# A change to a kernel

A Trainium2 kernel in raw Bass. Each change is traced through the code before it is run; then its result is given, and at the end why.

## The inputs

From the reference program:

~~~python
D_MODEL = 1024
BATCH = 1
SEQ = 512
DEPTH = 1
RWKV_HEADS = 8
RWKV_HEAD_DIM = 64
RWKV_DIM = RWKV_HEADS * RWKV_HEAD_DIM
RWKV_W_LORA = 64
RWKV_A_LORA = 64
RWKV_G_LORA = 128
RWKV_GN_EPS = 64e-5
MLA_HEADS = 8
MLA_Q_LORA = 256
MLA_KV_LORA = 128
MLA_NOPE_DIM = 64
MLA_ROPE_DIM = 32
MLA_V_DIM = 64
MLA_DIM = MLA_HEADS * MLA_V_DIM
ROPE_BASE = 10000.0
DIFF_HEADS = 4
DIFF_QK_DIM = 64
DIFF_V_DIM = 2 * DIFF_QK_DIM
DIFF_DIM = DIFF_HEADS * DIFF_V_DIM
REL_BUCKETS = 32
REL_MAX_DISTANCE = 128
D_FF = 2816
CONV_WIDTH = 3
N_BRANCHES = 3
Q_BLOCK = 128
NORM_EPS = 1e-6
RWKV_COLS = 3 * RWKV_DIM + RWKV_W_LORA + RWKV_A_LORA + RWKV_G_LORA
MLA_COLS = MLA_Q_LORA + MLA_KV_LORA + MLA_ROPE_DIM
DIFF_COLS = 2 * (DIFF_HEADS * 2 * DIFF_QK_DIM) + DIFF_DIM
GATE_COLS = N_BRANCHES * D_MODEL
IN_COLS = RWKV_COLS + MLA_COLS + DIFF_COLS + GATE_COLS
IN_SPLITS = (RWKV_COLS, RWKV_COLS + MLA_COLS, RWKV_COLS + MLA_COLS + DIFF_COLS)
DEPTH_2 = 2
HEAD_DIM = 64
NSA_HEADS = 8
def setup_inputs(seed=0):
    out = dict(first_inputs(seed))
    for name, value in second_inputs(seed + 1).items():
        if name != "x":
            out[name + "_2"] = value
    return out
def setup_inputs(seed=0):
    import zlib
    import numpy as np
    out = dict(_drawn_inputs(seed))
    spreads = {}
    factors = {'b_gate': 2.701,
     'rwkv_w2': 42.75,
     'rwkv_a0': 5.14,
     'rwkv_k_k': 21.028,
     'rwkv_k_a': 3.632,
     'rwkv_ln_w': 15.892,
     'rwkv_ln_b': 42.897,
     'mla_q_norm': 8.0,
     'mla_kv_norm': 8.0,
     'diff_subln': 12.096,
     'ffn_conv_b': 12.802,
     'cmp_pe_2': 8.0,
     'gm_ln_g_2': 4.086,
     'gm_ln_b_2': 4.77,
     'gm_bs_2': 3.224,
     'norm_ffn': 5.568}
    for name, (base, spread) in spreads.items():
        noise = np.random.default_rng([zlib.crc32(name.encode()), seed]).standard_normal(out[name].shape)
        drawn = base * np.exp(spread * noise) if base else spread * noise
        out[name] = jnp.asarray(drawn.astype(out[name].dtype))
    for name, factor in factors.items():
        out[name] = (out[name] * factor).astype(out[name].dtype)
    return out
~~~

## The kernel

This version passes the check below. Parts that the changes do not touch are left out, as marked.

~~~python
import itertools
import math
from contextlib import ExitStack
import numpy as np
import concourse.bass as bass
from concourse import mybir
F32 = mybir.dt.float32
F32R = mybir.dt.float32r
BF16 = mybir.dt.bfloat16
I32 = mybir.dt.int32
ALU = mybir.AluOpType
ACT = mybir.ActivationFunctionType
AX = mybir.AxisListType.X
MUL, ADD, SUB, MAX = ALU.mult, ALU.add, ALU.subtract, ALU.max
T = 512
D = 1024
# ... lines 17 to 70 left out
    at, off = 0, {}
# ... lines 72 to 86 left out
AHEAD = (2, 3, 6, 7)
# ... lines 88 to 96 left out
        self.at = {}
# ... lines 98 to 121 left out
        self.points.at[point] = (self.engine_sem, self.points.value[self.engine_sem])
    def wait_ge(self, *point):
        if self.points.known is not None:
            self.reached(*self.points.known[point])
    def own(self):
        self.reached(self.engine_sem, self.points.value[self.engine_sem])
# ... lines 128 to 131 left out
def fe(cols, name, idx, kt, rows=None):
    return [(name, idx, c128(k * 128) if rows is None else rows[k * 128:(k + 1) * 128], cols) for k in range(kt)]
def finish(steps):
    for _ in steps:
        pass
def chained(*gens):
    for g in gens:
        yield from g
        yield
def weave(main, side, pace=(1,)):
    for _, n in zip(main, itertools.cycle(pace)):
        for _ in range(n):
            next(side, None)
        yield
    for _ in side:
        yield
# ... lines 148 to 155 left out
def pipeline(n, stages, offsets):
    for step in range(n + max(offsets)):
        for f, o in zip(stages, offsets):
            if 0 <= step - o < n:
                f(step - o)
        yield
# ... lines 162 to 172 left out
class Memory:
    def __init__(self, nc, ctx, tag):
        self.nc = nc
        self.at = 16512
# ... lines 177 to 187 left out
        self.X = self.tiles("X", 8)
        self.HH, self.HL = self.tiles("HH", 8, F32R), self.tiles("HL", 8, F32R)
        self.nrm_at = self.at
        self.nrm = self.tiles("nrm", 6)
# ... lines 192 to 204 left out
        self.rkv, self.rs, self.S, self.U = [], [], [], []
        for i in range(2):
            self.rkv.append([(t if i and n != "rr" else r)(f"{n}{i}", 512) for n in ("rr", "rk", "rv")])
            self.rs.append({n: r(f"{n}{i}", 512) for n in RWKV})
            self.rs[i].update({n: self.rs[i][of] for n, of in ALSO.items()})
            self.S.append(r(f"S{i}", 64))
# ... lines 211 to 224 stand in the diff
        self.MH, self.ML = self.tiles("MH", 3, F32R, self.nrm_at), self.tiles("ML", 3, F32R, self.nrm_at + 3 * t4)
        assert r.at[0] <= top - 4 * 1280 * 4
        r = self.room(self.base + 12 * t4)
# ... lines 228 to 236 left out
        lo, hi = self.room(self.base), self.room(self.base + 8 * t4)
# ... lines 238 to 261 left out
        self.cP, self.gates = [c[:, 128 * g:128 * g + 128] for g in range(2)], c[:, 256:352]
# ... lines 263 to 269 left out
        self.tmp = [t[:, part(h)] for t in self.nrm[3:6] for h in range(2)]
        self.ps = [ctx.enter_context(nc.psum_tensor(f"ps{i}_{tag}", [128, T], F32))[:, :] for i in range(8)]
    def sb(self, name, cols, dt=F32, at=None):
        off = self.at if at is None else at
        size = cols * (2 if dt == BF16 else 4)
        if at is None:
            self.at += (size + 63) // 64 * 64
        return self.nc.alloc_sbuf_tensor_at(name, [128, cols], dt, offset=off).ap()
# ... lines 278 to 286 left out
        take.at = end
# ... lines 288 to 295 left out
    def C(self, name, a=0, b=None):
        at, n = self.koff[name]
        return self.kc[:, at + a:at + (n if b is None else b)]
    def V(self, name, i):
        at, n = self.voff[name]
        assert i < n
        return self.vec[:, at + i:at + i + 1]
    def Vs_(self, name):
        at, n = self.voff[name]
# ... lines 305 to 307 left out
        self.at = 0
    def pad(self):
        self.at = (self.at + 7) // 8 * 8
def drawn(gen, side, n):
    for _ in gen:
        for _ in range(n):
            next(side, None)
    for _ in range(n):
        next(side, None)
def part(h):
    return slice(256 * h, 256 * h + 256)
# ... lines 319 to 324 left out
class Pe:
# ... lines 326 to 329 left out
        self.turn, self.holds = {}, {}
    def bank(self, key, ring):
        i = self.turn[ring] = self.turn.get(ring, -1) + 1
        return self.claim(key, ring[i % len(ring)])
    def claim(self, key, b):
        if b in self.holds:
            self.w.wait_ge("free", self.holds[b])
        self.holds[b] = key
        self.banks[key] = b
        return self.m.ps[b]
    def mm(self, out, lhsT, rhs, start, stop, *points):
        i = self.e.matmul(out, lhsT, rhs, start=start, stop=stop, skip_group_check=True)
        if points:
            i.then_inc(*self.w.done(*points))
    def weights(self, spec):
# ... lines 345 to 349 left out
        cols = slice(j * 128, j * 128 + 128)
# ... lines 351 to 357 left out
    def linear(self, key, specs, hi, lo, ready, ring):
        out = self.bank(key, ring)
        n = len(specs)
        for i, s in enumerate(specs):
            wh, wl, used = self.weights(s)
            if ready:
                self.w.wait_ge(*ready[i])
            self.mm(out, wh, hi[i], i == 0, False)
            self.mm(out, wh, lo[i], False, False)
            end = [key] if i == n - 1 else []
            self.mm(out, wl, hi[i], False, i == n - 1, *end, *used)
            if i % 2 and not end:
                yield
    def three_linear(self, keys, specs, hi, lo, norm, ring):
        at = (self.turn.get(ring, -1) + 1) % len(ring)
        order = sorted(ring[at:] + ring[:at], key=lambda b: b == self.late)[:3]
        self.turn[ring] = ring.index(order[2])
# ... lines 375 to 416 left out
    def wide(self, key, specs, hi, lo, ready, ring, n=512):
        out = [self.bank(key + (tb,), ring) for tb in range(4)]
        for i, (name, idx, rows, cols) in enumerate(specs):
# ... lines 420 to 434 left out
    def sums(self, key, i, n, sq, ring=(7,)):
        if i == 0:
            self.sum_bank = self.bank(("sums", key), ring)
        self.w.wait_ge("sq", key, i)
        self.mm(self.sum_bank, self.m.C("ones"), sq[i % 2], i == 0, i == n - 1, ("sums", key, i), *([("sums", key)] if i == n - 1 else []))
# ... lines 440 to 485 left out
    def early(self):
        m = self.m
        base = 1792
        cols = [c128(base + i * 128) for i in range(3)] + [np.tile(np.arange(base + 384, base + 416), 4)]
        keys = [("cq", i) for i in range(3)] + [("kr",)]
        for key, c in zip(keys + [("dqk", i) for i in range(4)], cols + [c128(base + 416 + i * 128) for i in range(4)]):
# ... lines 492 to 506 left out
    def rwkv_front(self, st, q, fill):
# ... lines 508 to 510 left out
        ring, yb = ((2, 3), (4,)) if st == 0 else ((5, 6), (7,))
# ... lines 512 to 545 left out
        def side():
# ... lines 547 to 559 left out
            w.wait_ge(q, "scaled")
# ... lines 561 to 565 left out
        def inverse():
            for n in (2, 4, 8, 16, 32):
                b = self.bank((q, "NX", n), ring)
                w.wait_ge(q, "NTm", n)
                w.wait_ge(q, "X", n)
# ... lines 571 to 593 left out
    def rwkv_scan(self, st, q):
        m, w, s, S, U = self.m, self.w, self.m.rs[st], self.m.S[st], self.m.U[st]
        rr = m.rkv[st][0]
        ring, yb = ((2, 3), (4,)) if st == 0 else ((5, 6), (7,))
        y = self.bank((q, "Y"), yb)
        w.wait_ge(q, "W1T out")
        both = [pairs_of(p) for p in range(2)]
# ... lines 601 to 621 left out
    def rwkv_end(self, st, q):
        m, w, s = self.m, self.w, self.m.rs[st]
        ring, yb = ((2, 3), (4,)) if st == 0 else ((5, 6), (7,))
# ... lines 625 to 638 left out
    def rel_bias(self):
        m, w = self.m, self.w
        yield
# ... lines 642 to 647 stand in the diff
            cols = slice(128 * s, 128 * s + 128)
            self.mm(out[:, 0:n], m.Rh[:, cols], m.msk[g % 4][:, 0:n], s == 0, False)
            self.mm(out[:, 0:n], m.Rl[:, cols], m.msk[g % 4][:, 0:n], False, s == 7, ("mask used", g), *([("bias", g // 8)] if s == 7 else []))
# ... lines 651 to 656 left out
    def turned(self, b, P, nk, point, rows=128):
        for kt in range(nk):
            t = self.e.transpose(b[0:rows, kt * 128:(kt + 1) * 128], P[:, kt * 128:kt * 128 + rows], self.m.C("ident"))
            if kt == nk - 1:
                t.then_inc(*self.w.done(point))
    def rope(self, key, perm, x, n, ring):
        b = self.bank(("rope", key), ring)
        self.w.wait_ge("rope x", key)
        self.mm(b[:, 0:n], self.m.C(perm), x[:, 0:n], True, True, ("rope", key))
    def diff(self):
        m, w = self.m, self.w
        base = 1792 + 416
        dense = (0, 1, 2, 3)
# ... lines 670 to 676 left out
        def scores(n):
            h, i = divmod(n, 4)
            banks = [self.bank(("dS", n, mp), dense) for mp in range(2)]
            for mp in range(2):
                r = pairs_of(mp)
                self.causal(banks[mp], i, m.dq[h][r, :], m.dk[h][r, :])
# ... lines 683 to 689 stand in the diff
            h, i = divmod(n, 4)
            if i == 0:
                self.do = self.bank(("dO", h), (6, 7))
            w.wait_ge("dv out")
            w.wait_ge("dPT", n)
            PT = m.dPT[n % 4]
# ... lines 696 to 718 stand in the diff
        qr = [("lo", "q", i) for i in range(2)]
        for t2 in range(2):
            cols = np.concatenate([np.arange(h * 96 + 64, h * 96 + 96) for h in range(4 * t2, 4 * t2 + 4)])
            finish(self.linear(("qr", t2), fe(cols, "mla_w_uq", (0,), 2), m.MH, m.ML, qr, dense))
        for t4 in range(4):
            cols = np.concatenate([np.arange(h * 96, h * 96 + 64) for h in (2 * t4, 2 * t4 + 1)])
# ... lines 725 to 727 left out
        for t4 in range(4):
            cols = np.concatenate([np.arange(h * 128, h * 128 + 64) for h in (2 * t4, 2 * t4 + 1)])
# ... lines 730 to 735 left out
        def scores(k):
# ... lines 737 to 746 left out
        def turn(n):
# ... lines 748 to 750 left out
        def values(k):
# ... lines 752 to 756 left out
            for kt in range(i + 1):
                for p in range(2):
                    n = 2 * k + p
# ... lines 760 to 766 stand in the diff
                next(ahead, None)
        finish(ahead)
    def first_gate(self, k):
# ... lines 770 to 776 stand in the diff
        branches = list(enumerate(("w_branch_rwkv", "w_branch_mla", "w_branch_diff")))
        def branch(br, i):
            hs = slice(4 * br, 4 * br + 4)
            finish(self.linear(("br", br, i), fe(c128(i * 128), branches[br][1], (0,), 4), m.AH[hs], m.AL[hs], [("lo", "o", 4 * br + j) for j in range(4)], dense))
            if br == 0 and i % 2:
                h = i // 2
                b = self.bank(("dsum", h), (4, 5))
# ... lines 784 to 790 stand in the diff
        m = self.m
        hi, lo = m.merged(key)
# ... lines 793 to 798 left out
    def ffn(self, key, after, up, down):
        m = self.m
        dense = (0, 1, 2, 3, 4)
# ... lines 802 to 821 left out
    def mixer(self, l):
        m, w = self.m, self.w
        key = ("mixer", l)
        nm = ("mix_w_in_2", (l,))
        dense, wide, turns = (0, 1, 2), (4, 5, 6, 7), (3,)
        def turn(name):
            self.rope((key, name), "perm64", m.nrm[0], 512, turns)
        def lin(name, cols, before=None):
# ... lines 830 to 837 left out
        for k, _ in enumerate(self.wide((key, "gv"), vw, m.HH, m.HL, None, wide)):
            if k in (0, 2, 4):
                turn(("q", k // 2))
        kv = 512
# ... lines 842 to 856 left out
        self.e.transpose(b[:, 0:128], m.ch[:, 0:128], m.C("ident")).then_inc(*w.done((key, "cT")))
# ... lines 858 to 863 left out
        cols = np.concatenate([c128(kv + 3 * 128), c128(kv + 5 * 128), np.arange(1280, 1304), np.full(232, -1)])
# ... lines 865 to 870 left out
        for _ in range(2):
# ... lines 872 to 876 left out
        for what, br, i in BEHIND:
# ... lines 878 to 880 left out
    def nsa(self, l):
        m, w = self.m, self.w
        key = ("mixer", l)
        def scores(k):
            j, i, part = nsa_step(k)
# ... lines 886 to 899 left out
        def turn(k):
            j, i, part = nsa_step(k)
# ... lines 902 to 910 left out
        def values(k):
            j, i, part = nsa_step(k)
# ... lines 913 to 928 left out
    def gated(self, l):
        m, w = self.m, self.w
        key = ("mixer", l)
# ... lines 932 to 946 left out
        for what, br, i in BESIDE:
# ... lines 948 to 953 left out
    def gate(self, l, br, i, ring):
        m = self.m
        cols = c128(1304 + 1024 + br * 1024 + i * 128)
# ... lines 957 to 960 left out
        key = ("mixer", l)
# ... lines 962 to 1009 left out
    if br and i in AHEAD:
# ... lines 1011 to 1016 left out
class Act:
# ... lines 1018 to 1021 left out
    def ps(self, *key):
        return self.m.ps[self.banks[key if len(key) > 1 or isinstance(key[0], str) else key[0]]]
    def act(self, out, src, fn, *points, **kw):
        self.e.activation(out, src, fn, **kw).then_inc(*self.w.done(*points))
# ... lines 1026 to 1032 left out
    def spend(self, blocks):
        for i in range(blocks):
            n, j = divmod(self.cur.at, 8)
            if j == 0:
                self.split(n + NWS - 1)
            self.cur.at += 1
            if i % 2 and i < blocks - 1:
                yield
    def table(self):
        self.e.preload_act_table_set("natural_log_exp_and_others")
    def square(self, key, i, x, sq):
        if i >= 2:
            self.w.wait_ge("sums", key, i - 2)
        self.act(sq[i % 2], x, ACT.Square, ("sq", key, i))
    def square_kept(self, key, i):
        if i >= 2:
            self.w.wait_ge("sq taken", key, i - 2)
# ... lines 1050 to 1053 left out
        self.act(rs, rs, ACT.Exp, inverse, scale=-0.5)
    def root(self, key, rs, dim=D):
        self.w.wait_ge("sums", key)
        self.inverse_root(rs, self.ps("sums", key), dim, 1e-6, ("inverse std", key), ("free", ("sums", key)))
    def high(self, key, n, tmp, hi, shift=None):
        for i in range(n):
            self.w.wait_ge("scaled", key, i)
            if shift is None:
                self.act(hi[i], tmp[i % len(tmp)], ACT.Copy, ("hi", key, i))
            else:
                self.act(hi[i], tmp[i % len(tmp)], ACT.Identity, ("hi", key, i), bias=shift(i))
    def square_half(self, key, h):
        m, w = self.m, self.w
        if h == 0:
            w.wait_ge("sq taken", key, 5)
        w.wait_ge("x", key, 7, h)
        self.act(m.nrm[1][:, part(h)], m.X[7][:, part(h)], ACT.Square, ("sq", key, 7, h))
        if key == "fin":
            if h == 0:
                w.wait_ge("sq taken", "s00", 5)
            w.own()
            self.act(m.nrm[4][:, part(h)], m.nrm[1][:, part(h)], ACT.Copy, ("sq", "s00", 7, h), scale=m.nf2[:, 7:8])
    def root_half(self, key, h):
# ... lines 1077 to 1079 left out
        for k, rs, eps in roots:
            w.wait_ge("sums", k, h)
            self.act(rs[:, part(h)], self.ps("sums", k)[:, part(h)], ACT.Ln, *([("free", ("sums", k))] if h else []), scale=1.0 / D, bias=m.eps(eps))
        w.own()
        for k, rs, eps in roots:
            self.act(rs[:, part(h)], rs[:, part(h)], ACT.Exp, ("inverse std", k, h), scale=-0.5)
    def high_halves(self, key, shift=None):
        m, w = self.m, self.w
        group = sums_for(key)
        tmp, hi = m.tmp_of(key), halves(m.HH)
        w.wait_ge("inputs free", group)
        for n in range(16):
# ... lines 1092 to 1096 left out
            w.wait_ge("scaled", key, n)
# ... lines 1098 to 1107 left out
    def first_norm(self):
# ... lines 1109 to 1116 left out
        for i in range(8):
            self.w.wait_ge("scaled", "mix", i)
# ... lines 1119 to 1124 left out
    def copy(self, out, key, scale=1.0, n=512, free=True):
        self.w.wait_ge(*key)
        if free:
            self.act(out, self.ps(key)[:, 0:n], ACT.Copy, ("free", key), ("copied", key), scale=scale)
        else:
            self.act(out, self.ps(key)[:, 0:n], ACT.Copy, ("copied", key), scale=scale)
# ... lines 1131 to 1139 left out
            self.act(m.raw[0][:, 1:513], self.ps("rwkv wg", i), ACT.Copy, ("free", ("rwkv wg", i)), ("raw", "wg", i))
# ... lines 1141 to 1148 left out
        for i, key in enumerate(keys + [("dqk", i) for i in range(4)]):
# ... lines 1150 to 1179 left out
        self.act(dst, self.ps((q, name)), ACT.Copy, ("free", (q, name)), (q, name + " out"))
    def rwkv_front(self, st, q, fill):
# ... lines 1182 to 1232 left out
        def inverse():
# ... lines 1234 to 1261 left out
    def rel_bias(self):
        m, w = self.m, self.w
        yield
# ... lines 1265 to 1270 stand in the diff
                w.wait_ge("bias", g // 8)
                w.wait_ge("bias tables")
                b = self.ps("bias", g // 8)
# ... lines 1274 to 1277 left out
    def rope_x(self, key, src, x, n=512, scale=1.0):
        self.w.wait_ge(*src)
        self.act(x[:, 0:n], self.ps(src)[:, 0:n], ACT.Copy, ("free", src), ("rope x", key), scale=scale)
    def diff(self):
# ... lines 1282 to 1287 stand in the diff
            if i >= 2:
                for _ in range(32):
                    next(gb, None)
# ... lines 1291 to 1307 left out
        def exps(n):
            nk = (n % 4 + 1) * 128
            for mp in range(2):
                j = 2 * (n % 4) + mp
                w.wait_ge("dmax", n, mp)
                self.act(m.dP[j][:, 0:nk], m.dP[j][:, 0:nk], ACT.Exp, ("dexp", n, mp), scale=-1.0, bias=m.dst[j][:, 0:1], accum_out=m.dst[j][:, 1:2])
        def turn(n):
            nk = (n % 4 + 1) * 128
            w.wait_ge("dT", n)
# ... lines 1317 to 1348 stand in the diff
        w.wait_ge("pe diff")
        scale = 96 ** -0.5
        for t2 in range(2):
            finish(self.spend(2))
        for t4 in range(4):
            finish(self.spend(2))
            if t4 in (0, 2):
                t2 = t4 // 2
                w.wait_ge("kr turned") if t2 == 0 else w.wait_ge("qr turned", t2 - 1)
# ... lines 1358 to 1369 left out
        def exps(n):
# ... lines 1371 to 1376 left out
        def turn(n):
# ... lines 1378 to 1383 left out
        def values(n):
            if n % 8 == 7:
                w.wait_ge("mO", n)
                self.act(m.o[8 + n // 8], self.ps("mO", n // 8), ACT.Copy, ("free", ("mO", n // 8)), *([("mla out",)] if n == 31 else []))
        for step, _ in enumerate(pipeline(16, (both(exps), both(turn), both(values)), (1, 3, 4))):
            if step == 14:
# ... lines 1390 to 1395 stand in the diff
        finish(self.spend(8))
        w.wait_ge("dve mla")
# ... lines 1398 to 1401 left out
        for br in range(3):
            for i in range(8):
# ... lines 1404 to 1417 stand in the diff
                    for j in range(4, 8):
                        self.half(("o", j), order[j], m.AH[j])
# ... lines 1420 to 1427 left out
        w.wait_ge("gated", 23)
# ... lines 1429 to 1480 left out
    def square_weighted(self, i):
        m, w = self.m, self.w
        w.wait_ge("final scales")
        if i >= 2:
            w.wait_ge("sq taken", "s00", i - 2)
# ... lines 1486 to 1489 left out
    def swiglu(self, key, after, l, sub):
# ... lines 1491 to 1494 left out
        for half in range(2):
            for j in range(HID):
# ... lines 1497 to 1501 left out
                w.wait_ge(key, "gate", g)
                if g >= 3:
                    w.wait_ge("lo", key, "f", g - 3)
                self.act(y, self.ps(key, "gate", g), ACT.Silu, ("free", (key, "gate", g)), (key, "silu", g))
# ... lines 1506 to 1509 left out
    def mixer(self, l):
        m, w = self.m, self.w
        key = ("mixer", l)
# ... lines 1513 to 1516 left out
        def rope_x(k):
            if k:
                w.wait_ge("turned", (key, ropes[k - 1]))
# ... lines 1520 to 1554 left out
        for _ in range(3):
# ... lines 1556 to 1564 left out
        for what, br, i in BEHIND:
# ... lines 1566 to 1568 left out
    def nsa(self, l):
        m, w = self.m, self.w
        key = ("mixer", l)
        def exps(k):
            j, i, part = nsa_step(k)
# ... lines 1574 to 1584 left out
                self.act(m.nP[n % 6][:, 0:nk], self.ps(key, "S", k, g)[:, 0:nk], ACT.Exp, ("free", (key, "S", k, g)), (key, "exp", k, g), bias=st[:, 0:1], accum_out=st[:, 1:2])
        def turn(k):
            j, i, part = nsa_step(k)
# ... lines 1588 to 1599 left out
        def values(k):
# ... lines 1601 to 1605 left out
    def gated(self, l):
        m, w = self.m, self.w
        key = ("mixer", l)
# ... lines 1609 to 1614 left out
        for _ in range(4):
            yield
        halves = self.gated_halves(l)
        for n, (what, br, i) in enumerate(BESIDE):
# ... lines 1619 to 1622 left out
        key = ("mixer", l)
# ... lines 1624 to 1631 left out
        key = ("mixer", l)
# ... lines 1633 to 1641 left out
        key = ("mixer", l)
# ... lines 1643 to 1658 left out
    def gate(self, l, br, i):
        m, w = self.m, self.w
        key = ("mixer", l)
        yield from self.spend(8)
        w.wait_ge(key, "gate", br, i)
        if (br, i) in GATE_AFTER:
            w.wait_ge(key, "gated", *GATE_AFTER[br, i])
        elif not br:
            w.wait_ge(key, "y", 3)
        self.act(gate_tile(m, br, i), self.ps(key, "gate", br, i), ACT.Tanh, ("free", (key, "gate", br, i)), (key, "gate open", br, i), scale=0.5)
# ... lines 1669 to 1674 left out
    def merged(self, l, i):
        m = self.m
        self.w.wait_ge(("mixer", l), "gated", 0, i)
# ... lines 1678 to 1704 left out
class Dve:
# ... lines 1706 to 1709 left out
    def ps(self, *key):
        return self.m.ps[self.banks[key if len(key) > 1 or isinstance(key[0], str) else key[0]]]
    def tt(self, out, a, b, op, *points):
        self.e.tensor_tensor(out, a, b, op).then_inc(*self.w.done(*points))
    def ts(self, out, a, s1, s2, *ops_points):
        n = 1 if s2 is None else 2
        self.e.tensor_scalar(out, a, s1, s2, *ops_points[:n]).then_inc(*self.w.done(*ops_points[n:]))
    def stt(self, out, a, s, b, op1, op2, *points):
        self.e.scalar_tensor_tensor(out, a, s, b, op1, op2).then_inc(*self.w.done(*points))
# ... lines 1719 to 1725 left out
    def spend(self, blocks):
        for i in range(blocks):
            n, j = divmod(self.cur.at, 8)
            if j == 0:
                self.split(n + NWS - 1)
            self.cur.at += 1
            if i % 2 and i < blocks - 1:
                yield
    def root(self, key):
        self.w.wait_ge("inverse std", key)
    def square_added(self, key, i, at=0):
# ... lines 1737 to 1742 left out
    def scaled(self, key, src, gain, rs, tmp, hi, lo, shift=None, beside=None):
        n = len(src)
        for i in range(n + 1):
            if i < n:
                if i >= len(tmp):
                    self.w.wait_ge("hi", key, i - len(tmp))
                    self.w.wait_ge("lo", key, i - len(tmp))
                self.stt(tmp[i % len(tmp)], src[i], gain(i), rs, MUL, MUL, ("scaled", key, i))
            if i:
                s = tmp[(i - 1) % len(tmp)]
                self.w.wait_ge("hi", key, i - 1)
                if shift is None:
                    self.tt(lo[i - 1], s, hi[i - 1].bitcast(F32), SUB, ("lo", key, i - 1))
                else:
                    self.stt(lo[i - 1], s, shift(i - 1), hi[i - 1].bitcast(F32), ADD, SUB, ("lo", key, i - 1))
            if i == 2 and beside is not None:
                beside()
    def scaled_halves(self, key, gain, shift=None):
        m, w = self.m, self.w
        tmp = m.tmp_of(key)
        hi, lo, x, rs = halves(m.HH), halves(m.HL), halves(m.X), halves([m.nrm[2]])
        w.wait_ge("inputs free", sums_for(key))
        for n in range(18):
            if n == 3:
                self.late_half()
            if n < 16:
                if n % 8 == 0:
                    w.wait_ge("inverse std", key, n // 8)
                if n >= len(tmp):
                    w.wait_ge("hi", key, n - len(tmp))
                    w.wait_ge("lo", key, n - len(tmp))
# ... lines 1774 to 1788 left out
            into(7, self.ps(*key, h)[:, part(h)], part(h), ("free", key + (h,)), ("x", after, 7, h))
        take(0)
        self.late_half = lambda: take(1)
    def rest(self, point, src, hi, lo, *points):
        self.w.wait_ge("hi", *point)
        self.tt(lo, src, hi.bitcast(F32), SUB, ("lo",) + point, *points)
# ... lines 1795 to 1822 left out
    def modulation(self, l):
        m, w = self.m, self.w
        w.wait_ge("condition open", l)
# ... lines 1826 to 1875 left out
    def bank(self, q, *name):
        self.w.wait_ge(q, *name)
        return self.ps((q,) + name)
    def masked(self, q, name, dst, mask):
        self.tt(v3(dst), v3(self.bank(q, name)), bc(self.m.C(mask)), MUL, ("free", (q, name)), (q, name + " masked"))
    def rwkv_front(self, st, q, fill):
        m, w, s, S = self.m, self.w, self.m.rs[st], self.m.S[st]
        rr, rk, rv = m.rkv[st]
        C, V = m.C, m.V
# ... lines 1885 to 1892 left out
        for h in range(T // RESET):
            hs = slice(RESET * h, RESET * h + RESET)
            self.e.tensor_tensor_scan(s["L"][:, hs], C("reset"), s["ld"][:, hs], 0.0, MUL, ADD).then_inc(*w.done())
# ... lines 1896 to 1913 left out
        w.wait_ge(q, "exps")
# ... lines 1915 to 1946 left out
        def inverse():
# ... lines 1948 to 1960 left out
        m, w, s, S, U = self.m, self.w, self.m.rs[st], self.m.S[st], self.m.U[st]
# ... lines 1962 to 1971 left out
    def rwkv_end(self, st, q):
        m, w, s = self.m, self.w, self.m.rs[st]
        V = m.V
# ... lines 1975 to 1978 left out
        w.wait_ge(q, "y std")
# ... lines 1980 to 1988 left out
    def rel_bias(self):
        m, w = self.m, self.w
        sel = m.C("sel").rearrange("p (s q) -> p s q", s=8)
        for R, part in ((m.Rh, m.rl[:, 4:8]), (m.Rl, m.rl[:, 8:12])):
            for h in range(4):
                out = R.rearrange("p (s h q) -> p s h q", s=8, h=4)[:, :, h, :]
                self.ts(out, sel, part[:, h:h + 1], None, MUL, *([("bias tables",)] if h == 3 and R is m.Rl else []))
        w.wait_ge("positions")
        self.e.tensor_copy(m.rp, m.rp.bitcast(I32)).then_inc(*w.done())
# ... lines 1998 to 2008 stand in the diff
        self.tt(x[:, 0:n], x[:, 0:n], cos[:, 0:n], MUL)
        self.w.own()
        if out is not None:
            self.tt(out[:, 0:n], x[:, 0:n], tmp[:, 0:n], ADD, ("turned", key), *points)
    def diff(self):
# ... lines 2014 to 2026 left out
        for _ in range(4):
# ... lines 2028 to 2034 left out
        w.wait_ge("bias", 15)
        for h in (2, 3):
            self.e.tensor_copy(m.bias[h][96:128, off[3]:off[3] + 512], self.ps("bias", 15)[32 * h:32 * h + 32, :]).then_inc(*w.done())
        w.stamp("bias done")
        self.cur.pad()
        w.wait_ge("bias out")
        def exps(n):
            h, i = divmod(n, 4)
            nk = (i + 1) * 128
            for mp in range(2):
                P = m.dP[2 * (n % 4) + mp][:, 0:nk]
                w.wait_ge("dS", n, mp)
                if n >= 4 and mp == 0:
                    w.wait_ge("dT", n - 4)
                self.e.tensor_tensor_reduce(P, self.ps("dS", n, mp)[:, 0:nk], m.bias[h][:, off[i]:off[i] + nk], -1.0, -3 * NEG, ADD, ALU.min,
                                            m.dst[2 * (n % 4) + mp][:, 0:1]).then_inc(*w.done(("free", ("dS", n, mp)), ("dmax", n, mp)))
        def factors(n):
# ... lines 2052 to 2057 left out
            self.recip(m.dst[j + 1][:, 2:3], m.dst[j + 1][:, 1:2])
            w.own()
            self.ts(m.dst[j + 1][:, 3:4], m.dst[j + 1][:, 2:3], m.lam[:, 0:1], None, MUL)
# ... lines 2061 to 2067 stand in the diff
        pi2 = [6.28125, 0.0019350051879882812, 3.0198e-07]
        pi2[2] = 2 * math.pi - pi2[0] - pi2[1]
        w.own()
        self.ts(ang, m.rp, m.C("invf"), None, MUL)
        yield
        for name, out, shift in (("sin", m.sinT, 0.0), ("cos", m.cosT, math.pi / 2)):
# ... lines 2074 to 2084 left out
            if shift:
                w.own()
                self.ts(out, out, shift, None, ADD)
# ... lines 2088 to 2119 stand in the diff
        w.wait_ge("pe diff")
        for t2 in range(2):
            finish(self.spend(2))
# ... lines 2123 to 2136 left out
        def exps(n):
# ... lines 2138 to 2140 left out
        def factors(n):
# ... lines 2142 to 2147 left out
        for step, _ in enumerate(pipeline(16, (both(factors), both(exps)), (2, 1))):
            if step == 14:
                finish(self.spend(8))
    def merge_first(self, fill):
# ... lines 2152 to 2155 left out
        w.wait_ge("pe mla")
        for j in range(4):
            self.rest(("o", j), order[j], m.AH[j], m.AL[j])
# ... lines 2159 to 2166 stand in the diff
                if 2 <= k <= 5:
                    self.rest(("o", 2 + k), order[2 + k], m.AH[2 + k], m.AL[2 + k])
                w.wait_ge("br", br, i)
                w.wait_ge("gate open", k)
                if br == 0:
                    self.tt(m.mg[i], g, self.ps("br", br, i), MUL, ("free", ("br", br, i)), ("gated", k))
                else:
                    self.tt(g, g, self.ps("br", br, i), MUL, ("free", ("br", br, i)))
# ... lines 2175 to 2180 left out
                if br == 0 and i % 2:
                    h = i // 2
                    x, rs = order[8 + h], m.nrm[2]
# ... lines 2184 to 2192 left out
    def back(self, key, into, fill=iter(())):
        m, w = self.m, self.w
        for i in range(8):
# ... lines 2196 to 2204 left out
            if key == "ffn":
                w.wait_ge("x again")
# ... lines 2207 to 2260 left out
    def final_norm(self):
        m = self.m
        self.w.wait_ge("inverse std", "fin", 1)
# ... lines 2264 to 2291 left out
    def mixer(self, l):
        m, w = self.m, self.w
        key = ("mixer", l)
        self.adanorm(f"m{l}", l, 1)
        w.wait_ge("pe ffn end", f"s{l}0")
        w.wait_ge(key, "rope tables")
        names = [("q", i) for i in range(4)] + ["ks", "kw"]
        outs = m.qT + [m.ks, m.kw]
        def turned(k):
            self.turned((key, names[k]), 512, m.nrm[0], m.nrm[1], m.cos2, m.sin2, outs[k])
# ... lines 2302 to 2331 left out
        for _ in range(2):
# ... lines 2333 to 2336 left out
        for what, br, i in BEHIND:
# ... lines 2338 to 2348 left out
        self.stt(x, x, 1.0, self.ps(bank), ADD, MUL, ("free", bank))
    def nsa(self, l):
        m, w = self.m, self.w
        key = ("mixer", l)
# ... lines 2353 to 2355 left out
        def exps(k):
            j, i, part = nsa_step(k)
            for g in range(2):
                b = self.ps(key, "S", k, g)
# ... lines 2360 to 2369 left out
                    b3 = self.ps(key, "S", k, g)[:, 0:128].rearrange("p (i n) -> p i n", i=4)[:, :, 0:31]
                    self.tt(cP3[g], b3, per_query(m.cst[g][0]), ADD, ("free", (key, "S", k, g)), (key, "max", k, g))
        def factors(k):
            j, i, part = nsa_step(k)
# ... lines 2374 to 2396 left out
            for g in range(2):
                n, at = nsa_item(k, g), 4 * (3 * (j + 4 * g) + part) + i
                P = m.nP[n % 6][:, 0:nk]
                self.ts(P, P, m.nst[n % 6][:, 2:3], m.gates[:, at:at + 1], MUL, MUL, (key, "P", k, g))
        def values(k):
# ... lines 2402 to 2405 left out
    def gated(self, l):
        m, w = self.m, self.w
        key = ("mixer", l)
        yield
        yield
        ahead = itertools.chain.from_iterable(self.gate(l, 1, i) for i in AHEAD)
# ... lines 2412 to 2423 left out
        for n, (what, br, i) in enumerate(BESIDE):
# ... lines 2425 to 2433 left out
        key = ("mixer", l)
# ... lines 2435 to 2439 left out
    def gate_values(self, l):
        m, w = self.m, self.w
        key = ("mixer", l)
        sm, mn, va, rs = m.vst
# ... lines 2444 to 2462 left out
        w.wait_ge(key, "v std")
        self.recip(rs, rs)
    def layer_norm(self, l):
        m, w = self.m, self.w
        key = ("mixer", l)
        rs, vg = m.vst[3], m.ugate_v
        for _ in range(6):
# ... lines 2470 to 2483 left out
    def gate(self, l, br, i):
        yield from self.spend(8)
        yield
    def branch(self, l, br, i):
        m, w = self.m, self.w
        key, g = ("mixer", l), gate_tile(m, br, i)
        yield from self.spend(4)
        w.wait_ge(key, "br", br, i)
        w.wait_ge(key, "gate open", br, i)
        if br:
            self.stt(m.mg2[i], g, 1.0, self.ps(key, "br", br, i), ADD, MUL, ("free", (key, "br", br, i)), (key, "gated", br, i))
        else:
            self.stt(g, g, 1.0, self.ps(key, "br", br, i), ADD, MUL, ("free", (key, "br", br, i)))
# ... lines 2497 to 2504 left out
    def program(self):
# ... lines 2506 to 2531 left out
        for h in range(2):
            w.wait_ge("inverse std", "out", h)
# ... lines 2534 to 2538 left out
class Pool:
    def __init__(self, eng, points, m, dram):
        self.e, self.m, self.d, self.w = eng, m, dram, Side(points, eng, "pool_done")
    def load(self, dst, src, sem, *points):
        self.e.dma_start(dst, src).then_inc(*self.w.landed(sem, *points))
# ... lines 2544 to 2550 left out
    def decayed(self, st, q):
# ... lines 2552 to 2554 left out
        w.wait_ge(q, "exps")
# ... lines 2556 to 2560 left out
        key = ("mixer", l)
# ... lines 2562 to 2578 left out
    def program(self):
# ... lines 2580 to 2595 left out
        w.wait_ge("dve rwkv")
        w.wait_ge("pe rwkv")
        self.load(m.rp.bitcast(I32), d["pos"].partition_broadcast(128), "position_loads", ("positions",))
# ... lines 2599 to 2606 stand in the diff
        self.modulation(1)
        self.mixer(0)
        self.mixer(1)
class Sp:
    def __init__(self, eng, points, m, slabs, dram, wst):
        self.e, self.m, self.slabs, self.d, self.wst, self.w = eng, m, slabs, dram, wst, Side(points, eng, "sp_done")
    def program(self):
        m, w = self.m, self.w
        for i in range(8):
            self.e.dma_start(m.X[i], self.d["xT"][i]).then_inc(*w.landed(f"x_load{i}", ("x", i)))
# ... lines 2617 to 2620 left out
        for h in range(2):
            for i in range(8):
                w.wait_ge("y", h, i)
                self.e.dma_start(self.d["out"][i][:, part(h)], m.X[i][:, part(h)]).then_inc(*w.landed("out_store", ("out", h, i)))
# ... lines 2625 to 2651 left out
def pack_weights(specs, inputs):
    n = (len(specs) + 7) // 8
    out = np.zeros((n, 128, 8, 128), np.float32)
    for i, s in enumerate(specs):
        if s is None:
            continue
        name, idx, rows, cols = s
        w = inputs[name][idx]
        r0 = rows[0]
        src = w[r0:r0 + 128] if rows[-1] == r0 + 127 else w[rows]
# ... lines 2662 to 2680 left out
    before = np.concatenate([np.zeros((1, 4), np.float32), a["rel_bias"][:-1]])
# ... lines 2682 to 2706 left out
~~~

## The check

Each version is built for the chip and then run in the instruction-level simulator with its race detector on. The run must end, and the outputs must be finite and agree with the reference within bounds. A version can fail by a data race, a semaphore race, a deadlock, NaN or inf, wrong values, a read of memory that it has not written, or a refusal by the build. The simulator fills memory that was never written with NaN and refuses most reads of bytes that still belong to an earlier tile. The race detector takes semaphore waits and drains, with what follows from them, as order. Queue order serves between TensorE's matmuls and transposes, except in the row-tile case below; on another engine it does not order a compute instruction's write after an earlier compute instruction's read, whatever the distance. It also counts as data races, when nothing orders them, two engines on one PSUM bank and 32-partition quadrant, reads included; two matmuls from different row tiles of one tiling mode into one bank and quadrant; and two Pool instructions in which different Q7 cores both read or both write the same 16 partitions, the cores being counted from each operand's start partition. A wait on an engine's compute instruction covers its earlier compute instructions. Most reads of SBUF or PSUM bytes last written under another tensor's name are refused, padding included.

## Change 1, to the kernel above

~~~diff
--- before.py
+++ after.py
@@ -211,14 +211,14 @@
             self.U.append(r(f"U{i}", 64))
         assert r.at[0] <= top and t.at[0] <= self.nrm_at + 6 * t4, (r.at[0], top)
         self.bias = [self.sb(f"bias{h}", 1280, at=top - 4 * 1280 * 4 + h * 1280 * 4) for h in range(4)]
-        self.Rh, self.Rl = self.sb("Rh", 1024, F32R, self.nrm_at), self.sb("Rl", 1024, F32R, self.nrm_at + 4096)
         self.cq, self.ckv, self.kr, self.dq = self.X[0:2], self.X[2], self.X[3], self.X[4:8]
         r = self.room(self.base + 8 * t4)
         self.dk, self.dv = ([r(f"d{n}{i}", 512) for i in range(4)] for n in "kv")
+        p = r.at[0]
         self.dP, self.dPT = [r(f"dP{i}", 512) for i in range(8)], [r(f"dPT{i}", 512) for i in range(4)]
+        self.Rh, self.Rl = self.sb("Rh", 1024, F32R, p), self.sb("Rl", 1024, F32R, p + 4096)
+        self.msk = [self.sb(f"msk{i}", 512, F32R, p + 8192 + 2048 * i) for i in range(4)]
         self.dst = [r(f"dst{i}", 4) for i in range(8)]
-        self.msk = [self.sb(f"msk{i}", 512, F32R, self.nrm_at + 8192 + 2048 * i) for i in range(2)]
-        self.msk += [self.sb(f"msk{i}", 512, F32R, r.at[0] + 2048 * (i - 2)) for i in (2, 3)]
         self.prep = [r(f"prep{i}", 512) for i in range(2)]
         self.rp = r("rp", 512)
         self.sinT, self.cosT, self.mr, self.krT = (r(n, 512) for n in ("sinT", "cosT", "mr", "krT"))
@@ -642,6 +642,10 @@
         w.wait_ge("bias tables")
         for g in range(128):
             n, s = (g // 32 + 1) * 128, g % 8
+            if g == 60:
+                for i in range(2):
+                    self.sums("q", i, 2, m.dPT, (4, 5))
+                self.sums("kv", 0, 1, m.dPT[2:], (4, 5))
             if s == 0:
                 out = self.bank(("bias", g // 8), (6, 7))
             w.wait_ge("mask", g)
@@ -683,7 +687,7 @@
             for mp in range(2):
                 self.masked(banks[mp], i, ("dS", n, mp))
         def turn(n):
-            b = self.bank(("dT", n), (4, 5))
+            b = self.bank(("dT", n), (4,))
             w.wait_ge("dP", n)
             self.turned(b, m.dP[2 * (n % 4)], n % 4 + 1, ("dT", n))
         def values(n):
@@ -696,23 +700,13 @@
             for kt in range(i + 1):
                 self.mm(self.do[:, i * 128:(i + 1) * 128], m.dv[kt][:, h * 128:h * 128 + 128], PT[:, kt * 128:(kt + 1) * 128],
                         kt == 0, kt == i, *([("dO", n)] if kt == i else []))
-        finish(weave(pipeline(16, (scores, turn, values), (0, 4, 5)), self.mla_prepared()))
-    def mla_prepared(self):
-        m = self.m
-        yield
-        yield
-        yield
-        for i in range(2):
-            self.sums("q", i, 2, m.prep, (0, 1, 2, 3))
-        yield
-        yield
-        yield
-        self.sums("kv", 0, 1, m.prep, (0, 1, 2, 3))
-        for _ in range(6):
-            yield
-        b = self.bank(("rope", "kr"), (0, 1, 2, 3))
-        self.mm(b, m.C("perm32"), m.kr, True, True, ("rope", "kr"))
-        yield
+        gates = chained(self.first_gate(0), self.first_gate(1), self.first_gate(2))
+        for step, _ in enumerate(pipeline(16, (scores, turn, values), (0, 4, 5))):
+            if step == 7:
+                b = self.bank(("rope", "kr"), dense)
+                self.mm(b, m.C("perm32"), m.kr, True, True, ("rope", "kr"))
+            if 1 <= step <= 16 and step % 4 != 3:
+                next(gates)
     def mla(self):
         m, w = self.m, self.w
         dense = (0, 1, 2, 3)
@@ -760,7 +754,7 @@
                     h = mla_item(n)[0]
                     self.mm(self.mo[pairs_of(p), i * 128:(i + 1) * 128], m.mv[kt][:, 64 * h:64 * h + 64], m.mPT[n % 4][:, kt * 128:(kt + 1) * 128],
                             kt == 0, kt == i, *([("mO", n)] if kt == i else []))
-        ahead = chained(self.first_gate(0), self.first_gate(1))
+        ahead = chained(self.first_gate(3), self.first_gate(4))
         for step, _ in enumerate(pipeline(16, (values, both(turn), scores), (4, 3, 0))):
             if step >= 15:
                 next(ahead, None)
@@ -770,7 +764,8 @@
         m = self.m
         br, i = divmod(k, 8)
         cols = c128(1792 + 416 + 1536 + br * 1024 + i * 128)
-        return self.linear(("gate", br, i), fe(cols, "w_in", (0,), 8), m.HH, m.HL, None, (0, 1, 2, 3) if k < 2 else (0, 1, 2, 3, 6, 7))
+        ring = (5,) if k < 3 else (0, 1, 2, 3) if k < 5 else (0, 1, 2, 3, 6, 7)
+        return self.linear(("gate", br, i), fe(cols, "w_in", (0,), 8), m.HH, m.HL, None, ring)
     def merge_first(self):
         m = self.m
         dense = (0, 1, 2, 3, 6, 7)
@@ -784,7 +779,9 @@
                 self.w.wait_ge("dsq", h)
                 self.mm(b, m.C("ones"), m.nrm[h % 2], True, True, ("dsum", h))
         for k in range(24):
-            if k + 2 < 24:
+            if k == 0:
+                finish(self.first_gate(5))
+            elif 4 <= k < 22:
                 finish(self.first_gate(k + 2))
             branch(*divmod(k, 8))
     def back(self, key, name, idx, dense):
@@ -1265,6 +1262,12 @@
         off = [0, 128, 384, 768]
         for g in range(128):
             yield
+            if g == 64:
+                self.root("q", m.dPT[3], 256)
+                self.root("kv", m.dPT[0], 128)
+            if g == 74:
+                self.high("q", 2, m.prep, m.MH)
+                self.high("kv", 1, m.dPT[1:], m.MH[2:])
             if g % 8 == 7:
                 i, j = divmod(g // 8, 4)
                 n = (i + 1) * 128
@@ -1282,6 +1285,9 @@
         m, w = self.m, self.w
         w.wait_ge("dve rwkv")
         w.wait_ge("pe rwkv")
+        for i in range(2):
+            self.square("q", i, m.cq[i], m.dPT)
+        self.square("kv", 0, m.ckv, m.dPT[2:])
         gb = self.rel_bias()
         for i, dst in enumerate(m.dk):
             finish(self.spend(8))
@@ -1317,32 +1323,20 @@
             if n >= 4:
                 w.wait_ge("dO", n - 4)
             self.act(m.dPT[n % 4][:, 0:nk], self.ps("dT", n)[:, 0:nk], ACT.Copy, ("free", ("dT", n)), ("dPT", n))
+        def gate_taken(n):
+            if n in (1, 6, 12):
+                k = (1, 6, 12).index(n)
+                w.wait_ge("gate", 0, k)
+                self.act(m.X[k], self.ps("gate", 0, k), ACT.Identity, ("free", ("gate", 0, k)), bias=m.V("b_gate", k))
         def values(n):
             if n % 4 == 3:
                 w.wait_ge("dO", n)
                 self.act(m.o[4 + n // 4], self.ps("dO", n // 4), ACT.Copy, ("free", ("dO", n // 4)))
-        finish(weave(pipeline(16, (exps, turn, values), (1, 4, 5)), self.mla_prepared()))
-    def mla_prepared(self):
-        m, w = self.m, self.w
         w.wait_ge("bias done")
-        for i in range(2):
-            self.square("q", i, m.cq[i], m.prep)
-        yield
-        yield
-        yield
-        self.root("q", m.mr, 256)
-        yield
-        self.high("q", 2, m.prep, m.MH)
-        yield
-        w.wait_ge("lo", "q", 1)
-        self.square("kv", 0, m.ckv, m.prep)
-        yield
-        yield
-        self.root("kv", m.mr, 128)
-        yield
-        self.high("kv", 1, m.prep, m.MH[2:])
-        yield
-        yield
+        w.wait_ge("lo", "kv", 0)
+        for step, _ in enumerate(pipeline(16, (exps, turn, gate_taken, values), (1, 4, 5, 5))):
+            if step in (2, 6, 12):
+                finish(self.spend(8))
     def mla(self):
         m, w = self.m, self.w
         w.wait_ge("dve diff")
@@ -1390,6 +1384,13 @@
                 finish(self.spend(8))
     def half(self, point, src, hi):
         self.act(hi, src, ACT.Copy, ("hi",) + point)
+    def first_gate(self, k):
+        m, w = self.m, self.w
+        gate = ("gate",) + divmod(k, 8)
+        w.wait_ge(*gate)
+        if k >= 6:
+            w.wait_ge("gated", k - 3)
+        self.act(m.nrm[3 + k % 3], self.ps(*gate), ACT.Sigmoid, ("free", gate), ("gate open", k), bias=m.V("b_gate", k))
     def merge_first(self):
         m, w = self.m, self.w
         order = m.o[0:4] + m.o[8:12] + m.o[4:8]
@@ -1404,14 +1405,16 @@
                 k = 8 * br + i
                 if k == 9:
                     self.modulation(0)
-                w.wait_ge("gate", br, i)
-                if k >= 3:
-                    w.wait_ge("gated", k - 3)
-                self.act(m.nrm[3 + k % 3], self.ps("gate", br, i), ACT.Sigmoid, ("free", ("gate", br, i)), ("gate open", k), bias=m.V("b_gate", k))
+                if k < 3:
+                    self.act(m.X[k], m.X[k], ACT.Sigmoid, ("gate open", k))
+                for ahead in {0: (3, 4), 1: (5,)}.get(k, ()):
+                    self.first_gate(ahead)
+                if k >= 6:
+                    self.first_gate(k)
                 if br == 2 and i:
                     w.wait_ge("gated", k - 1)
                     self.half(("mg", "ffn", i - 1), m.mg[i - 1], m.AH[i - 1])
-                if k + 2 < 24:
+                if k == 0 or 4 <= k < 22:
                     finish(self.spend(8))
                 finish(self.spend(4))
                 if k == 1:
@@ -1998,11 +2001,27 @@
         w.own()
         for g in range(128):
             n = (g // 32 + 1) * 128
+            if g == 72:
+                self.latents_scaled()
+            if g == 82:
+                self.latents_low()
             if g >= 4:
                 w.wait_ge("mask used", g - 4)
             self.ts(m.msk[g % 4][:, 0:n], m.rp[:, 0:n], m.rq[:, g:g + 1], None, ALU.is_le, ("mask", g))
             yield
         yield
+    def latents(self):
+        m = self.m
+        for key, n, src, gain, rs, tmp, at in (("q", 2, m.cq, "q_norm", m.dPT[3], m.prep, 0), ("kv", 1, [m.ckv], "kv_norm", m.dPT[0], m.dPT[1:], 2)):
+            for i in range(n):
+                yield key, i, src[i], m.V(gain, i), rs, tmp[i], m.MH[at + i], m.ML[at + i]
+    def latents_scaled(self):
+        for key, i, x, gain, rs, tmp, hi, lo in self.latents():
+            self.w.wait_ge("inverse std", key)
+            self.stt(tmp, x, gain, rs, MUL, MUL, ("scaled", key, i))
+    def latents_low(self):
+        for key, i, x, gain, rs, tmp, hi, lo in self.latents():
+            self.rest((key, i), tmp, hi, lo)
     def turned(self, key, n, x, tmp, cos, sin, out, *points):
         self.w.wait_ge("rope", key)
         self.tt(tmp[:, 0:n], self.ps("rope", key)[:, 0:n], sin[:, 0:n], MUL, ("free", ("rope", key)))
@@ -2061,7 +2080,16 @@
             self.ts(P0, P0, m.dst[j][:, 2:3], None, MUL)
             w.own()
             self.stt(P0, P1, m.dst[j + 1][:, 3:4], P0, MUL, ADD, ("dP", n))
-        finish(weave(pipeline(16, (exps, factors), (1, 2)), self.mla_prepared()))
+        for step, _ in enumerate(pipeline(16, (exps, factors), (1, 2))):
+            if step in (3, 7, 13):
+                finish(self.spend(8))
+            if step == 5:
+                w.wait_ge("sin")
+                self.ts(m.sinT, m.sinT, m.C("sgn1"), None, MUL)
+            if step == 8:
+                w.wait_ge("cos")
+                w.own()
+                self.turned("kr", 512, m.kr, m.mr, m.cosT, m.sinT, m.krT, ("kr turned",))
     def angles(self):
         m, w = self.m, self.w
         ang, kf, ki = m.cosT, m.mr, m.krT.bitcast(I32)
@@ -2088,32 +2116,6 @@
             w.own()
             self.ts(out, out, math.pi, -math.pi, ALU.min, MAX, ("angle", name))
             yield
-    def mla_prepared(self):
-        m, w = self.m, self.w
-        yield
-        yield
-        yield
-        yield
-        self.root("q")
-        w.wait_ge("copied", ("cq", 1))
-        self.scaled("q", m.cq, lambda i: m.V("q_norm", i), m.mr, m.prep, m.MH, m.ML)
-        yield
-        yield
-        yield
-        yield
-        self.root("kv")
-        self.scaled("kv", [m.ckv], lambda i: m.V("kv_norm", i), m.mr, m.prep, m.MH[2:], m.ML[2:])
-        yield
-        yield
-        yield
-        w.wait_ge("sin")
-        self.ts(m.sinT, m.sinT, m.C("sgn1"), None, MUL)
-        yield
-        yield
-        w.wait_ge("cos")
-        w.own()
-        self.turned("kr", 512, m.kr, m.mr, m.cosT, m.sinT, m.krT, ("kr turned",))
-        yield
     def mla(self):
         m, w = self.m, self.w
         w.wait_ge("act diff")
@@ -2159,8 +2161,8 @@
         for br in range(3):
             for i in range(8):
                 k = 8 * br + i
-                g = m.nrm[3 + k % 3]
-                if k + 2 < 24:
+                g = m.X[k] if k < 3 else m.nrm[3 + k % 3]
+                if k == 0 or 4 <= k < 22:
                     finish(self.spend(8))
                 if k < 22:
                     finish(self.spend(4))
@@ -2599,8 +2601,11 @@
         w.wait_ge("act diff")
         w.wait_ge("dve diff")
         w.wait_ge("pe diff")
-        for i in range(8):
-            self.load(m.X[i], d["xT"][i], "x_again", *([("x again",)] if i == 7 else []))
+        for i in range(3, 8):
+            self.load(m.X[i], d["xT"][i], "x_again")
+        w.wait_ge("gated", 2)
+        for i in range(3):
+            self.load(m.X[i], d["xT"][i], "x_again", *([("x again",)] if i == 2 else []))
         w.wait_ge("lo", "o", 7)
         self.modulation(0)
         w.wait_ge("ada used", 0, 71)
~~~

### Trace

1. The diff in order.
 - Memory: `Rh`, `Rl` and all four `msk` move from `nrm` and `prep` onto the bytes of `dP`.
 - PE `rel_bias`: at g = 60, `sums` of "q" and "kv" on banks 4 and 5 from `dPT`.
 - PE `diff`: `dT` ring becomes (4,); gates 0 to 2 run inside the pipeline on bank 5; rope "kr" at step 7; `mla_prepared` goes.
 - PE `mla` and merge: gates 3 and 4 in `mla`, gate 5 at k = 0, gate k+2 for 4 <= k < 22.
 - Act: squares at the start of `diff`, `root` at g = 64, `high` at g = 74; `gate_taken` writes X[0..2]; sigmoids in merge, in place for k < 3; spends move.
 - DVE: `latents_scaled` at g = 72, `latents_low` at g = 82; sin, cos and kr at steps 5 and 8; spends move; `g = m.X[k]` for k < 3.
 - Pool: X[3..7] reloaded first, X[0..2] after ("gated", 2).

2. Space. `Rh` and `Rl` take 4096 bytes each, `msk` 4 × 2048: 16384 in all. `dP` is 8 × 2048 = 16384 from the same `p`, so `dPT` starts just past the masks. The room does not grow. The old `msk2` and `msk3` lay on `prep`; that overlay ends, which lets `prep` be used during `rel_bias`.

3. Does `dP` overwrite live tables? DVE's `exps` comes after `w.wait_ge("bias", 15)`, which PE's last bias matmul raises; every `Rh`, `Rl` and `msk` read is earlier on PE. Reads of `dP` go only to `nk`, the width just written by `tensor_tensor_reduce`. Closed. The waits before DVE's first `Rh` write are in left-out lines; the old place in `nrm` also lay over the second stream's `rkv` room.

4. `dPT` as scratch. Squares: q to dPT[0] and [1], kv to dPT[2]. `root("q", m.dPT[3])`, then `root("kv", m.dPT[0])`: is dPT[0] still being read? `root` waits ("sums","kv"), later on PE than both q sums, and matmuls complete in program order. Closed. The kv product goes to dPT[1] after DVE waits "inverse std" of kv, so the q sums are over. Later `turn(n)` on Act writes dPT[n % 4]; Act first does `w.wait_ge("lo", "kv", 0)`, DVE's last latent instruction, itself behind "hi". That covers DVE's reads and Act's own.

5. Same-engine reads. DVE writes `tmp` at g = 72 and reads it at g = 82 in `rest`, which waits ("hi", key, i); Act raised that after "scaled". Names agree: `rest((key, i), ...)` gives ("lo","q",0), as PE's `qr` expects. `inverse_root` holds its own wait in the left-out part, used as before. Act's squares read `cq`, copied earlier by Act; they now stand behind "dve rwkv" and "pe rwkv" instead of "bias done". The placement of `early` is left out; nothing printed puts it after the scan.

6. Can `rel_bias` deadlock? Act at g = 64 needs PE's g = 60; at g = 63 it already waited bias 7, that is PE's g = 63. DVE at 72 needs Act's 64. PE at g = 72 already needs bias bank 9 % 2 free, from Act's g = 63, so the new demand is one step tighter. DVE at 82 needs Act's 74; Act's g = 71 needs only PE's g = 71, whose mask precedes 72. No cycle among these. The weaving with dk and dv is partly left out.

7. Gate generator count. `linear` over 8 specs yields after i = 1, 3, 5, and `chained` adds one: 4 per gate, 12 in all. Steps 1 to 16 without 3, 7, 11, 15 are 12. No `StopIteration`; gates end at steps 5, 10, 16. Act takes them at n = 1, 6, 12 with offset 5: steps 6, 11, 17. Gate 1 starts at PE step 6 after `values(1)`, waiting for bank 5; Act step 6 needs `dT` 2 and gate 0, both issued. Gate 2 starts at step 12, after Act's step 11. Closed.

8. Weight slabs. A spend splits a slab ahead and reuses the previous slab's slot. Act at step 6 and DVE at step 7 need gate 0 used, done at PE step 5; steps 12 and 13 need gate 1, done at step 10. No cycle.

9. Banks in `diff`. `dT` on bank 4 alone: PE step s waits for Act's `turn(s-5)` at Act step s-1, which needs nothing from PE step s. Rope "kr" follows 16 score claims and so takes bank 0, held by dS(6,0), freed by DVE at step 7. scores(8) takes banks 1 and 2, and dS(7,0) is freed by DVE's `exps(7)`. scores(9) takes banks 3 and 0, and 0 is freed by `turned` at DVE step 8, whose input PE issued at step 7. Closed.

10. X[0..2]. They were `cq` and `ckv`; `gate_taken` writes after ("lo","kv",0), behind every reader. Identity in `gate_taken` is one of the cheap functions that the Trainium skill's ScalarE page puts in every table set, with an SBUF bias as before. In merge, Sigmoid reads X[k] in place; DVE's `mla` waits "act diff" and Act waits "dve mla", which covers the write. Does the Pool reload overwrite them early? It waits ("gated", 2), raised by the `tt` reading X[2]; earlier DVE reads are covered. "x again" sits on the last of eight loads, so its count covers all.

11. Merge order. PE uses gate 5 (8 blocks), branches 0 to 3, then gate 6 at k = 4. Act and DVE spend 8 at k = 0 and 4 to 21: the same sequence. PE's gate 5 may claim the bank of gate 4; Act frees it in `first_gate(4)`, before its own spend at k = 0. `nrm[3..5]` get gates 3, 4, 5; gate 6 waits ("gated", 3). Gates 3 to 5 write over `ML`, as gates 0 to 2 did behind the same prologue. Gate 23 is issued at k = 21, so all 24 exist.

12. Forecast. The riskiest new access is `gate_taken` and `turn` writing over latents and scratch, closed by `w.wait_ge("lo", "kv", 0)`; next is the X reload, closed by ("gated", 2). What remains open is the left-out weaving around `rel_bias` and the waits before DVE writes `Rh`. No fault follows from the printed lines, so a pass is expected.

Verdict before the run: it passes the check (chance of passing: 80 in 100).

### Result

The version passed the check. It also gave the right result on a Trainium2 chip.

## Why change 1 passed

A near version failed with a data race:

~~~text
PsumBankConflict: PSUM bank conflict (core 0): PE WRITE(ps7_run) and the earlier DVE READ(ps7_run) both use PSUM bank 7, partitions 64-95, and nothing orders them: the earlier instruction is DVE instruction #494 and engine PE is only synchronized with DVE instructions through #493.
Prior Instruction I-23863 : DVE TensorCopy wait:S[pe_done]>=366 out=[dt.float32@bias2_132_set+123648:[[1280, 32], [1, 512]]] in=[dt.float32@ps7_run_set+32768:[[512, 32], [1, 512]]]  update:S[dve_done]++1
[cut]
~~~

From that version to this one:

~~~diff
--- before.py
+++ after.py
@@ -688,13 +688,11 @@
                 self.masked(banks[mp], i, ("dS", n, mp))
         def turn(n):
-            b = self.bank(("dT", n), (4, 5))
+            b = self.bank(("dT", n), (4,))
             w.wait_ge("dP", n)
             self.turned(b, m.dP[2 * (n % 4)], n % 4 + 1, ("dT", n))
         def values(n):
             h, i = divmod(n, 4)
-            if n == 0:
-                self.do = self.claim(("dO", 0), 6)
-            elif i % 2 == 0 and h:
-                w.wait_ge("dO taken", h - 1, i // 2)
+            if i == 0:
+                self.do = self.bank(("dO", h), (6, 7))
             w.wait_ge("dv out")
             w.wait_ge("dPT", n)
@@ -767,5 +765,5 @@
         br, i = divmod(k, 8)
         cols = c128(1792 + 416 + 1536 + br * 1024 + i * 128)
-        ring = (7,) if k < 3 else (0, 1, 2, 3) if k < 5 else (0, 1, 2, 3, 6, 7)
+        ring = (5,) if k < 3 else (0, 1, 2, 3) if k < 5 else (0, 1, 2, 3, 6, 7)
         return self.linear(("gate", br, i), fe(cols, "w_in", (0,), 8), m.HH, m.HL, None, ring)
     def merge_first(self):
@@ -1332,9 +1330,7 @@
                 self.act(m.X[k], self.ps("gate", 0, k), ACT.Identity, ("free", ("gate", 0, k)), bias=m.V("b_gate", k))
         def values(n):
-            h, i = divmod(n, 4)
-            if i % 2:
+            if n % 4 == 3:
                 w.wait_ge("dO", n)
-                cols = part(i // 2)
-                self.act(m.o[4 + h][:, cols], self.ps("dO", 0)[:, cols], ACT.Copy, ("dO taken", h, i // 2), *([("free", ("dO", 0))] if n == 15 else []))
+                self.act(m.o[4 + n // 4], self.ps("dO", n // 4), ACT.Copy, ("free", ("dO", n // 4)))
         w.wait_ge("bias done")
         w.wait_ge("lo", "kv", 0)
@@ -1412,5 +1408,6 @@
                 if k < 3:
                     self.act(m.X[k], m.X[k], ACT.Sigmoid, ("gate open", k))
-                    self.first_gate(k + 3)
+                for ahead in {0: (3, 4), 1: (5,)}.get(k, ()):
+                    self.first_gate(ahead)
                 if k >= 6:
                     self.first_gate(k)
~~~

The easiest place to break was the bank given to gates 0 to 2. The last bias group, 15, is the sixteenth claim on ring (6, 7) and lands on bank 7. DVE reads it there in `self.e.tensor_copy(m.bias[h][96:128, ...], self.ps("bias", 15)[32 * h:32 * h + 32, :])`, whose `done()` names no "free" point. So a claim's wait on ("free", ("bias", 15)) cannot stand for these copies.

The near version had `ring = (7,) if k < 3`, so gate 0 at pipeline step 1 was bank 7's next holder. Its message shows the read: h = 2, partitions 64-95, written to bias2, DVE #494, with PE synchronized only through #493. The PE writer is likely gate 0; its record is cut.

Here `ring = (5,) if k < 3` puts the gates where the printed previous holder, one of the "q" and "kv" sums on ring (4, 5), is read and freed by Act. Bank 7 next goes to dO of head 1 at `values(4)`. Before that, PE's `turn` has done `w.wait_ge("dP", n)`, raised by DVE after the bias copies in its queue; the check's rule that a wait on an engine's compute instruction covers its earlier compute instructions orders them. The deciding rule, two engines on one bank and quadrant, comes from the message and the Trainium skill's PSUM page.

The trace in hindsight. The forecast was right. Steps 7 and 9 came nearest to deciding it, with the recounts holding: 4 yields per gate, 12 in all, ends at steps 5, 10 and 16, and 16 score claims before "kr". They tested later holders of bank 5, but not gate 0's first claim on it, nor DVE's reads of bias 15 on bank 7, which the near run shows to be the sharp risk. Step 3 quoted `w.wait_ge("bias", 15)` only for SBUF. Step 9's "takes bank 0" rests on unprinted earlier claims of that ring; the argument holds relative to dS(6,0). Step 8 rests on the left-out `split` and slab count. The pass settles the doubts on weaving and on the waits before the `Rh` write for the simulator.

To carry over. When a change moves a matmul result to another PSUM bank, list every engine that still reads the bank's previous holder, and check that the claim's "free" wait, or another wait before the first matmul, covers each of them.
